# A change to a kernel

A Trainium2 kernel in raw Bass. Each change is traced through the code before it is run; then its result is given, and at the end why.

## The inputs

From the reference program:

~~~python
D_MODEL = 1024
BATCH = 1
SEQ = 1024
DEPTH = 1
CHUNK = 64
Q_BLOCK = 128
HEAD_DIM = 64
SB_HEADS = 8
SW_HEADS = 8
SW_KV_HEADS = 2
SW_GROUP = SW_HEADS // SW_KV_HEADS
SB_WIDTH = SB_HEADS * HEAD_DIM
SW_WIDTH = SW_HEADS * HEAD_DIM
SW_KV_WIDTH = SW_KV_HEADS * HEAD_DIM
MIX_WIDTH = SB_WIDTH + SW_WIDTH
IN_WIDTH = 3 * SB_WIDTH + SW_WIDTH + 2 * SW_KV_WIDTH
IN_SPLITS = [SB_WIDTH, 2 * SB_WIDTH, 3 * SB_WIDTH, 3 * SB_WIDTH + SW_WIDTH,
             3 * SB_WIDTH + SW_WIDTH + SW_KV_WIDTH]
WINDOW = 128
WINDOW_CHUNKS = WINDOW // CHUNK
KV_SPAN = 2 * Q_BLOCK
N_BUCKETS = 32
MAX_DISTANCE = 128
N_EXPERTS = 32
TOP_K = 4
D_FF = 1024
SWIGLU_LIMIT = 7.0
SWIGLU_ALPHA = 1.702
MOE_BLOCK = 128
RMS_EPS = 1e-5
kernel_name = "hybrid_stickbreak_swa_sinks_moe_block"
_drawn_inputs = setup_inputs
def setup_inputs(seed: int = 0) -> dict:
    key = jax.random.key(seed)
    ks = jax.random.split(key, 20)
    f32 = jnp.float32
    n = lambda k, shape, s: (jax.random.normal(k, shape, f32) * s)
    return {
        "x": n(ks[0], (BATCH, SEQ, D_MODEL), 1.0),
        "attn_norm": 1.0 + n(ks[1], (DEPTH, D_MODEL), 0.05),
        "w_in": n(ks[2], (DEPTH, D_MODEL, IN_WIDTH), D_MODEL ** -0.5),
        "b_in": n(ks[3], (DEPTH, IN_WIDTH), 0.02),
        "sb_out_norm": 1.0 + n(ks[4], (DEPTH, SB_WIDTH), 0.05),
        "sw_out_norm": 1.0 + n(ks[5], (DEPTH, SW_WIDTH), 0.05),
        "sinks": n(ks[6], (DEPTH, SW_HEADS), 0.5),
        "rel_bias_table": n(ks[7], (N_BUCKETS, SW_HEADS), 0.5),
        "w_out": n(ks[8], (DEPTH, MIX_WIDTH, D_MODEL), MIX_WIDTH ** -0.5),
        "b_out": n(ks[9], (DEPTH, D_MODEL), 0.02),
        "ffn_norm": 1.0 + n(ks[10], (DEPTH, D_MODEL), 0.05),
        "w_router": n(ks[11], (DEPTH, D_MODEL, N_EXPERTS), D_MODEL ** -0.5),
        "b_router": n(ks[12], (DEPTH, N_EXPERTS), 0.01),
        "w_gate_up": n(ks[13], (DEPTH, N_EXPERTS, D_MODEL, 2 * D_FF), D_MODEL ** -0.5),
        "b_gate_up": n(ks[14], (DEPTH, N_EXPERTS, 2 * D_FF), 0.02),
        "w_down": n(ks[15], (DEPTH, N_EXPERTS, D_FF, D_MODEL), D_FF ** -0.5),
        "b_down": n(ks[16], (DEPTH, N_EXPERTS, D_MODEL), 0.02),
        "final_norm": 1.0 + n(ks[17], (D_MODEL,), 0.05),
    }
def setup_inputs(seed=0):
    import zlib
    import numpy as np
    out = dict(_drawn_inputs(seed))
    spreads = {}
    factors = {'sinks': 6.489, 'b_gate_up': 6.841, 'b_down': 7.836}
    for name, (base, spread) in spreads.items():
        noise = np.random.default_rng([zlib.crc32(name.encode()), seed]).standard_normal(out[name].shape)
        drawn = base * np.exp(spread * noise) if base else spread * noise
        out[name] = __import__('jax').numpy.asarray(drawn.astype(out[name].dtype))
    for name, factor in factors.items():
        out[name] = (out[name] * factor).astype(out[name].dtype)
    return out
~~~

## The kernel

This version passes the check below. Parts that the changes do not touch are left out, as marked.

~~~python
from contextlib import ExitStack
import numpy as np
import concourse.bass as bass
from concourse import mybir
ALU = mybir.AluOpType
ACT = mybir.ActivationFunctionType
AX = mybir.AxisListType
F32 = mybir.dt.float32
F32R = mybir.dt.float32r
BF16 = mybir.dt.bfloat16
I32 = mybir.dt.int32
U32 = mybir.dt.uint32
P = 128
D = 1024
S = 1024
KT = D // P
NT = S // P
HD = 64
NH = 8
FF = 1024
# ... lines 21 to 23 left out
EXTRA = 64
# ... lines 25 to 30 left out
SPAN = 2 * P
# ... lines 32 to 34 left out
QK_CHUNKS, V_CHUNKS = 13, 5
CHUNKS = QK_CHUNKS + V_CHUNKS
W_SLOTS = 4
PAIRS = NH // 2
ORDER = (0, 4, 13, 1, 5, 14, 12, 2, 6, 15, 17, 3, 7, 16, 8, 9, 10, 11)
PAIR_CHUNKS = (3, 6, 10, 14)
FIRST, AHEAD = 3, (4, 4, 4, 3)
V_ORDER = (13, 14, 15, 17, 16)
# ... lines 43 to 48 stand in the diff
C_PAD_ROW = C_TOK_LO + NT
C_HALF = C_PAD_ROW + 2
C_ITEM_NO = C_HALF + 1
C_CODE = C_ITEM_NO + N_OVER
# ... lines 53 to 57 left out
def program(nc, x, attn_norm, w_in, b_in, sb_out_norm, sw_out_norm, sinks, rel_bias_table, w_out, b_out,
# ... lines 59 to 67 left out
    with ExitStack() as ctx:
# ... lines 69 to 83 left out
        ident_b = keep("ident_b", [P, P], BF16)
        causal_b = keep("causal_b", [P, P], BF16)
# ... lines 86 to 94 left out
        sinks_bc = keep("sinks_bc", [P, NH], F32)
        neg_max = keep("neg_max", [P, 2, NH], F32)
        row_sum = keep("row_sum", [P, 2, NH], F32)
# ... lines 98 to 107 left out
        def kb(name, shape, dtype, k):
            return at(name, shape, dtype, k * KB)
# ... lines 110 to 114 left out
        qk_pair = kb("qk_pair", [P, 2, 2, S], F32, 114)
        qk_sw = kb("qk_sw", [P, 5, S], F32, 130)
        v_pair = kb("v_pair", [P, 2, NT, P], F32, 150)
        v_sw = kb("v_sw", [P, NT, P], F32, 158)
        v_t = kb("v_t", [P, 2, 512], F32, 162)
        tA = kb("tA", [P, 2, S], F32, 166)
        tB = kb("tB", [P, 2, S], F32, 174)
        wT = kb("wT", [P, 2, NT, P], F32, 182)
        o_sb = kb("o_sb", [P, NT, 512], F32, 190)
        mix_bc = kb("mix_bc", [P, 2, 512], F32, 110)
        xn = kb("xn", [P, 2, D], F32, 166)
        onehot = kb("onehot", [NE, REL], F32, 174)
        rel_tab = kb("rel_tab", [NE, NH], F32, 176)
        rel_row = kb("rel_row", [NH, REL], F32, 177)
        inb_rows = kb("inb_rows", [CHUNKS, P], F32, 179)
        xt = kb("xt", [P, 3, D], F32, 190)
# ... lines 131 to 138 stand in the diff
        wo_high = kb("wo_high", [P, KT, D], F32R, 18)
        wo_low = kb("wo_low", [P, KT, D], F32R, 50)
        wo_sb = kb("wo_sb", [P, KT, D], F32, 82)
        h2 = kb("h2", [P, D], F32, 82)
        h2T = kb("h2T", [P, KT, P], F32, 86)
# ... lines 144 to 175 left out
        GT = at("GT", [NE, S], F32, Y + 4 * KB)
# ... lines 177 to 189 left out
        bank = ctx.enter_context(nc.psum_tensor("bank", [P, 8, 512], F32))
        ident = cst[:, C_ID:C_ID + P]
        def col(k):
            return st[:, k:k + 1]
# ... lines 194 to 225 left out
        v_done, o_kept = sem("v_done"), sem("o_kept")
        proj_ready, proj_done = sem("proj_ready"), sem("proj_done")
        bias_ready = sem("bias_ready")
        z_ready, ln_done, sum_done = sem("z_ready"), sem("ln_done"), sem("sum_done")
        logw_ready, w_ready = sem("logw_ready"), sem("w_ready")
        wt_psum, wt_done, o_done = sem("wt_psum"), sem("wt_done"), sem("o_done")
# ... lines 232 to 234 left out
        wo_high_ready, wo_split = sem("wo_high_ready"), sem("wo_split")
        mix_high_ready, mix_split = sem("mix_high_ready"), sem("mix_split")
        op_ready, xb_ready, x2_ready, x2_ssq, x2_var, x2_rstd = (
            sem("op_ready"), sem("xb_ready"), sem("x2_ready"), sem("x2_ssq"), sem("x2_var"), sem("x2_rstd"))
# ... lines 239 to 255 left out
        y_ready = sem("y_ready")
        act_passed, dve_passed, pe_passed, sp_passed, pool_passed = (
            sem("act_passed"), sem("dve_passed"), sem("pe_passed"), sem("sp_passed"), sem("pool_passed"))
        fb_ready, fin_sum, fin_ssq, fin_var, fin_rstd, fin_ready = (
# ... lines 260 to 272 stand in the diff
            wide = blocks(u) > 4
            if wide and nxt % 2:
                nxt += 1
            b = nxt % 4
# ... lines 277 to 283 left out
        def z(u):
            n = blocks(u)
            if units[u][2] == "sw":
                return bank[:, u % 2, 0:n * P]
            if n > 4:
                return bank[:, z_bank[u]:z_bank[u] + 2, :].rearrange("p a b -> p (a b)")[:, 0:n * P]
            return bank[:, z_bank[u], 0:n * P]
        HALF_STEPS = 3 * KT
        fill_end, halves_at, at_step = [], {}, 2 * FIRST * HALF_STEPS
        for p in range(PAIRS):
            begin = at_step
            for j in range(16):
                part = range(12) if j < 12 else range(12, 16)
# ... lines 297 to 311 left out
        def add_groups(key, n):
            first_group[key] = len(groups)
            for b in range(0, n, 4):
                groups.append((key, b, min(4, n - b)))
        for n in range(2 * FIRST):
            if v_half(n) is not None:
                add_groups(("v", v_half(n)), 4)
# ... lines 319 to 330 stand in the diff
            return not isinstance(key, int) and key[0] == "mix"
        def groups_through(key):
            n = blocks(key) if isinstance(key, int) else 4
            return first_group[key] + (n + 3) // 4
        def emptied_through(key):
            return sum(not is_mix(g[0]) for g in groups[:groups_through(key)])
        block = ctx.enter_context(nc.Block())
        @block.sync
        def _(sp):
            def load_chunk(at):
# ... lines 341 to 343 left out
                if 8 <= c < 12:
                    for half in range(2):
                        c0 = 1536 + HD * (c - 8 + 4 * half)
                        sp.dma_start(w_st[:, slot, :, HD * half:HD * half + HD],
                                     w_in[:, c0:c0 + HD].rearrange("(k p) f -> p k f", p=P)).then_inc(d_w[slot], 16)
                    return
                c0 = {12: 2048, 17: 2176}.get(c, 128 * c if c < 8 else 1024 + 128 * (c - 13))
                sp.dma_start(w_st[:, slot], w_in[:, c0:c0 + P].rearrange("(k p) f -> p k f", p=P)
                             ).then_inc(d_w[slot], 16)
            for t in range(3):
                sp.dma_start(xt[:, t], x[t * P:(t + 1) * P, :]).then_inc(d_x[t], 16)
                if t == 0:
                    sp.dma_start(cst[:], constants).then_inc(d_const, 16)
                    sp.dma_start(attn_bc[:], attn_norm.to_broadcast([P, D])).then_inc(d_attn, 16)
            small = [
# ... lines 359 to 368 left out
                lambda: sp.dma_start(sinks_bc[:], sinks.to_broadcast([P, NH])).then_inc(d_vb, 16),
# ... lines 370 to 454 left out
            sp.dma_start(final_bc[:], final_norm.rearrange("(a d) -> a d", a=1).to_broadcast([P, D])).then_inc(d_tail, 16)
# ... lines 456 to 463 left out
        def _(pool):
            pool.wait_ge(d_const, 16)
            def rstd(ready, n, done, dst, src):
                pool.wait_ge(ready, n)
                pool.tensor_tensor(dst, src, cst[:, C_HALF:C_HALF + 1], ALU.pow).then_inc(done, 1)
            for t in range(NT):
                rstd(var_done, t + 1, rstd_done, col(16 + t), col(8 + t))
            pool.wait_ge(d_swb, 16)
            pool.wait_ge(rstd_done, NT)
            pool.memset(swbias[0:64, :, 192:256], NEG).then_inc(bias_ready, 1)
            pool.wait_ge(bias_ready, 1)
# ... lines 475 to 488 stand in the diff
            for k in range(2):
                pool.dma_start(acc_dram[S + k * P:S + (k + 1) * P, :], y_sb[:]).then_inc(d_scatter, 16)
            def own(step, ins):
                ins.then_inc(pool_step, 1)
                pool.wait_ge(pool_step, step)
# ... lines 494 to 511 left out
            def add_rows(src, k, parts):
                pool.indirect_dma_start(acc_dram.rearrange("r (q d) -> (r q) d", q=parts), bass.IndirectOffsetOnAxis(
                    ap=scat_idx[:, k:k + 1].bitcast(U32), axis=0), src[:, 0:D // parts], None,
                    compute_op=ALU.add).then_inc(d_scatter, 16)
# ... lines 516 to 566 left out
        def _(pe):
            pe.wait_ge(d_const, 16)
            for t in range(NT):
                pe.wait_ge(xn_done, t + 1)
                for g in range(2):
# ... lines 572 to 577 left out
                    mm.then_inc(xnT_ready, 1)
            pe.wait_ge(d_rel, 32)
            pe.matmul(bank[0:NH, 7, 0:REL], rel_tab[:], onehot[:], start=True, stop=True).then_inc(setup_pe, 1)
# ... lines 581 to 584 left out
            def project_steps(begin, end):
                for step in range(begin, end):
                    c, half, r = step // (2 * HALF_STEPS), step // HALF_STEPS % 2, step % HALF_STEPS
                    n, k = 2 * c + half, r // 3
                    if r == 0:
# ... lines 590 to 594 left out
                        if n >= 1 + early:
                            pe.wait_ge(proj_done, n - early)
                    w_h, w_l = in_high[:, c % 2, k, :], in_low[:, c % 2, k, :]
                    cols = slice(512 * half, 512 * half + 512)
                    a, b = ((w_h, hT_high), (w_l, hT_high), (w_h, hT_low))[r % 3]
                    mm = pe.matmul(bank[:, proj_bank(n), :], a, b[:, k, cols], start=(r == 0), stop=(r == HALF_STEPS - 1))
                    if r == HALF_STEPS - 1:
                        mm.then_inc(proj_ready, 1)
            def wait_group(g):
                if g >= 2:
                    key = groups[g - 2][0]
                    n = sum(is_mix(x[0]) == is_mix(key) for x in groups[:g - 1])
                    if is_mix(key):
                        pe.wait_ge(mix_split, n)
                    else:
                        pe.wait_ge(wt_done, n)
            def turn(key):
# ... lines 612 to 618 stand in the diff
                else:
                    pe.wait_ge(mix_ready, 2 * key[1] + key[2] + 1)
                    src = o_row[:, key[1] % 2, key[2], :]
                for b in range(n):
                    g = first_group[key] + b // 4
                    if b % 4 == 0:
                        wait_group(g)
                    mm = pe.transpose(bank[:, 4 + g % 2, P * (b % 4):P * (b % 4) + P], src[:, P * b:P * b + P], ident)
                    if b % 4 == 3 or b == n - 1:
# ... lines 628 to 676 stand in the diff
                    pe.wait_ge(mix_split, 2 * t + 2)
                    if t == 0:
                        pe.wait_ge(wo_split, KT)
                        pe.wait_ge(logw_ready, SB)
                    else:
                        pe.wait_ge(x2_ready, t)
                for step in steps:
                    k, half = step // 2, step % 2
                    cols = slice(512 * half, 512 * half + 512)
                    m_h, m_l = mix_high[:, t % 2, k, :], mix_low[:, t % 2, k, :]
                    for a, b, first, last in ((m_h, wo_high, k == 0, False), (m_h, wo_low, False, False),
                                              (m_l, wo_high, False, k == KT - 1)):
                        mm = pe.matmul(bank[:, 2 + half, :], a, b[:, k, cols], start=first, stop=last)
                if steps[-1] == 2 * KT - 1:
                    mm.then_inc(op_ready, 1)
            def turn_h2(t, g):
                if g == 0:
                    pe.wait_ge(h2_ready, t + 1)
                if t == 0 and g == 0:
                    pe.wait_ge(d_vb, 48)
                if t >= 1 and g == 0:
                    pe.wait_ge(pos_ready, t)
                if t >= 1 or g >= 1:
                    pe.wait_ge(h2T_ready, 2 * t + g)
                for b in range(4):
                    k = 4 * g + b
                    mm = pe.transpose(bank[:, 7, P * b:P * b + P], h2[:, P * k:P * k + P], ident)
                mm.then_inc(h2T_psum, 1)
            def router(t):
                pe.wait_ge(h2T_ready, 2 * t + 2)
                for k in range(KT):
                    mm = pe.matmul(bank[:, 7, 0:3 * NE], h2T[:, k, :], wrt[:, k:k + 3, :].rearrange("p k e -> p (k e)"),
                                   start=(k == 0), stop=(k == KT - 1))
                mm.then_inc(lg_ready, 1)
            def ranks(t):
                pe.wait_ge(gates_ready, t + 1)
                for s in range(t):
# ... lines 714 to 733 stand in the diff
                    turn(("v", v_half(n)))
            ahead, filled = 0, 2 * FIRST * HALF_STEPS
            for u in range(NU):
                reach = 1 if u >= SB else 3
                while ahead < NU and ahead <= u + (2 if ahead < SB and blocks(ahead) > 4 else 1 if ahead > SB else reach):
                    scores(ahead)
                    ahead += 1
                for m in v_halves_at(u - 1):
                    turn(("v", m))
# ... lines 743 to 757 stand in the diff
            def slots(n, e):
                pe.wait_ge(sel_ready, n + 1)
                for k in range(2):
                    for t in range(NT):
                        mm = pe.matmul(bank[:, 6, 8 * k:8 * k + 6], sel[:, t, P * k:P * k + P],
                                       route[:, t, bass.ds(e, 1), :].rearrange("p a b -> p (a b)"),
                                       start=(t == 0), stop=(t == NT - 1))
                mm.then_inc(slots_psum, 1)
            def turn_rows(n):
                pe.wait_ge(d_gather, 16 * n + 16)
                for b in range(2):
                    for kk in range(4):
                        k = 4 * b + kk
                        mm = pe.transpose(bank[:, 1 + 2 * b, P * kk:P * kk + P], xg[:, 0, P * k:P * k + P], ident)
                    mm.then_inc(xT_psum, 1)
            def turn_extra_rows(n, n_tok):
                with pe.If(n_tok > P):
                    pe.wait_ge(d_gather_over, 16 * n + 16)
                    pe.sem_inc(pe_passed, 1)
                    for k in range(KT):
                        mm = pe.transpose(bank[:, 0, EXTRA * k:EXTRA * k + EXTRA], xg[0:EXTRA, 1, P * k:P * k + P],
                                          cst[0:EXTRA, C_ID:C_ID + EXTRA])
                    mm.then_inc(xo_psum, 1)
# ... lines 781 to 783 left out
            def expert_bias(i, h):
# ... lines 785 to 788 left out
                for g in range(2):
                    c0 = FF * g + HALF * h
                    pe.matmul(bank[:, 2 * h + g, :], pick[:], bias_hl[:, c0:c0 + HALF], start=True, stop=False)
            def hidden(i, h, ks):
                for k in ks:
# ... lines 794 to 800 left out
                    mm.then_inc(unit_used, 1)
# ... lines 802 to 919 left out
        def _(act):
            steps = [0]
            def chain(ins):
                steps[0] += 1
                ins.then_inc(act_step, 1)
                act.wait_ge(act_step, steps[0])
# ... lines 926 to 960 left out
            def empty(key):
                n = blocks(key) if isinstance(key, int) else 4
                for b in range(0, n, 4):
                    g = first_group[key] + b // 4
                    w = min(4, n - b)
                    act.wait_ge(wt_psum, g + 1)
                    src = bank[:, 4 + g % 2, 0:w * P].rearrange("p (k t) -> p k t", k=w)
                    if not isinstance(key, int):
                        m = key[1]
                        p, half = V_ORDER[m // 2] - QK_CHUNKS, m % 2
                        if p >= 2 and p < PAIRS:
                            act.wait_ge(o_done, 16 * (p - 1))
                        dst = v_sw[:, 4 * half:4 * half + 4, :] if p == PAIRS else v_pair[:, p % 2, 4 * half:4 * half + 4, :]
                    else:
                        if b == 0 and key >= 2:
                            act.wait_ge(o_done, key - 1)
                        dst = wT[:, key % 2, b:b + w, :] if key < SB else tD[:, key % 2, 0:w, :]
                    act.copy(dst, src).then_inc(wt_done, 1)
                    if not isinstance(key, int):
                        act.sem_inc(v_done, 1)
# ... lines 981 to 998 left out
            def softplus_tail(u):
                a = tA[:, u % 2, 0:blocks(u) * P]
                act.wait_ge(z_ready, u + 1)
# ... lines 1002 to 1004 left out
                chain(act.activation(a, a, ACT.Exp, scale=-1.0))
                act.activation(a, a, ACT.Ln, bias=1.0).then_inc(ln_done, 1)
            def weights(u):
                i, h, kind = units[u]
                act.wait_ge(logw_ready, u + 1)
                if kind == "sb":
# ... lines 1011 to 1019 stand in the diff
                if part:
                    act.wait_ge(o_row_done, i + 1)
                    src = o_row[:, i % 2, 1]
                else:
                    act.wait_ge(o_kept, SB // 2 - NT + i + 1)
                    if i == 0:
                        act.wait_ge(wo_split, KT)
                    src = o_sb[:, i]
                chain(act.activation(junk[:, 0:512], src, ACT.Square, accum_out=col(24 + n)))
                act.sem_inc(mix_ssq, 1)
            def sink_term(i):
                act.wait_ge(es_in, i + 1)
                act.activation(sw_den[:, 1], sw_den[:, 0], ACT.Exp).then_inc(es_done, 1)
# ... lines 1033 to 1043 left out
            def x2_square(t):
                act.wait_ge(x2_ready, t + 1)
                chain(act.activation(junk[:], x2[:, t % 2], ACT.Square, accum_out=col(t)))
                act.sem_inc(x2_ssq, 1)
            def h2_turned(t, g):
                act.wait_ge(h2T_psum, 2 * t + g + 1)
                if g == 0 and t >= 1:
                    act.wait_ge(lg_ready, t)
                act.copy(h2T[:, 4 * g:4 * g + 4, :], bank[:, 7, :].rearrange("p (k t) -> p k t", k=4)
                         ).then_inc(h2T_ready, 1)
            def soft_gates(t):
                act.wait_ge(ex_in, t + 1)
                act.activation(exl[:], lg[:], ACT.Exp, bias=col(80)).then_inc(ex_done, 1)
            def mix_high_part(t, part):
                g = first_group[("mix", t, part)]
                act.wait_ge(wt_psum, g + 1)
                if t >= 2:
# ... lines 1061 to 1094 stand in the diff
                    act.copy(x_high[:, 4 * b:4 * b + 4, :], bank[:, 1 + 2 * b, :].rearrange("p (k t) -> p k t", k=4)
                             ).then_inc(x_high_ready, 1)
            def extra_rows(n, n_tok):
                with act.If(n_tok > P):
                    act.wait_ge(xo_psum, n + 1)
                    act.copy(xo[:], bank[:, 0, :].rearrange("p (k t) -> p k t", k=KT)).then_inc(xo_ready, 1)
# ... lines 1101 to 1105 left out
            def high_part(i, us):
                for u in us:
                    if u < 2 * KT:
                        act.wait_ge(d_gu[u // 2], 32 * i + 32)
                        src = gu_w[:, u // KT, u % KT, :, :].rearrange("p g f -> p (g f)")
                    else:
                        act.wait_ge(d_dn[u // 2 - KT], 16 * i + 16)
                        src = dn_w[:, u - 2 * KT, :]
                    act.wait_ge(unit_used, UNITS * i + (u + 1))
                    act.copy(w_high[:, u % RING, :], src).then_inc(high_ready, 1)
# ... lines 1116 to 1203 left out
        def _(dve):
            steps = [0]
            def chain(ins):
                steps[0] += 1
                ins.then_inc(dve_step, 1)
                dve.wait_ge(dve_step, steps[0])
# ... lines 1210 to 1215 left out
            def variance(ssq, n, width, dst, src, done):
                dve.wait_ge(ssq, n)
                dve.tensor_scalar(dst, src, 1.0 / width, EPS, ALU.mult, ALU.add).then_inc(done, 1)
            dve.wait_ge(d_attn, 16)
            variance(ssq_done, 1, D, col(8), col(0), var_done)
            def hT_low_part(t):
                for g in range(2):
                    dve.wait_ge(hT_high_done, 2 * t + g + 1)
                    ks, cols = slice(4 * g, 4 * g + 4), slice(P * t, P * t + P)
                    dve.tensor_tensor(hT_low[:, ks, cols], bank[:, 4 + g, :].rearrange("p (k t) -> p k t", k=4),
                                      hT_high[:, ks, cols], ALU.subtract).then_inc(hT_done, 1)
# ... lines 1227 to 1243 left out
            dve.tensor_copy(rel_row[:], bank[0:NH, 7, 0:REL]).then_inc(setup_done, 1)
# ... lines 1245 to 1254 left out
            def stick(u):
# ... lines 1256 to 1259 left out
                if u >= 2:
                    dve.wait_ge(wt_psum, groups_through(u - 2))
                dve.tensor_tensor_scan(tb[:, ::-1], ta[:, ::-1], ta[:, ::-1], 0.0, ALU.add, ALU.max).then_inc(sum_done, 1)
                dve.wait_ge(sum_done, u + 1)
                dve.tensor_tensor(tb, z(u), tb, ALU.subtract).then_inc(logw_ready, 1)
            def keep_out(j):
# ... lines 1266 to 1294 stand in the diff
                                  bank[:, 6, :].rearrange("p (h d) -> p h d", h=NH),
                                  sw_den[:, 3].unsqueeze(2).to_broadcast([P, NH, HD]), ALU.mult
                                  ).then_inc(o_row_done, 1)
            def mix_variance(i, part):
                n = 2 * i + part
                variance(mix_ssq, n + 1, 512, col(24 + n), col(24 + n), mix_var)
            def mix_rows(i, part):
                n = 2 * i + part
                dve.wait_ge(mix_rstd, n + 1)
                if n == 0:
                    dve.wait_ge(d_mix, 32)
                if i >= 2 and part == 0:
                    dve.wait_ge(wt_psum, groups_through(("mix", i - 2, 0)))
                src = o_row[:, i % 2, 1] if part else o_sb[:, i]
                dve.scalar_tensor_tensor(o_row[:, i % 2, part], src, col(40 + n), mix_bc[:, part],
                                         ALU.mult, ALU.mult).then_inc(mix_ready, 1)
            for u in range(SB):
# ... lines 1312 to 1315 left out
                if u >= 4 and u % 2 == 0:
                    keep_out(u // 2 - 2)
            def residual(t):
                dve.wait_ge(op_ready, t + 1)
# ... lines 1320 to 1327 stand in the diff
                    dve.wait_ge(h2T_psum, 2 * t)
                dve.scalar_tensor_tensor(h2[:], x2[:, t % 2], col(64 + t), ffn_bc[:], ALU.mult, ALU.mult
                                         ).then_inc(h2_ready, 1)
            def routing(t):
# ... lines 1332 to 1336 left out
                dve.tensor_scalar(col(80), top8[:, 0:1], -1.0, None, ALU.mult).then_inc(ex_in, 1)
# ... lines 1338 to 1353 left out
                part = [route[:, t, :, 3 + k] for k in range(3)]
# ... lines 1355 to 1362 left out
            def places(t):
                dve.wait_ge(rank_ready, t + 1)
                chain(dve.scalar_tensor_tensor(pos[:, t, :], bank[:, 7, P:P + NE], 1.0, mask_b[:, t, :], ALU.add, ALU.mult))
                chain(dve.tensor_scalar(pos[:, t, :], pos[:, t, :], -1.0, None, ALU.add))
                dve.tensor_copy(GT[:, P * t:P * t + P], bank[0:NE, 7, 2 * P:3 * P]).then_inc(pos_ready, 1)
            def mix_low_part(t, part):
                g = first_group[("mix", t, part)]
                dve.wait_ge(mix_high_ready, 2 * t + part + 1)
# ... lines 1371 to 1413 stand in the diff
            dve.memset(item_tab[:], 0)
            chain(dve.tensor_scalar(first_n[:], cnt[:], float(ITEM), None, ALU.min))
            dve.tensor_copy(item_tab[:, 0:NE], cst[:, C_CODE:C_CODE + NE])
# ... lines 1417 to 1420 left out
            dve.tensor_scalar(bias_raw[:, FF:2 * FF], bias_raw[:, FF:2 * FF], 1.0, None, ALU.add).then_inc(bias_up, 1)
# ... lines 1422 to 1581 left out
    row = np.arange(P)
# ... lines 1583 to 1621 left out
~~~

## The check

Each version is built for the chip and then run in the instruction-level simulator with its race detector on. The run must end, and the outputs must be finite and agree with the reference within bounds. A version can fail by a data race, a semaphore race, a deadlock, NaN or inf, wrong values, a read of memory that it has not written, or a refusal by the build. The simulator fills memory that was never written with NaN and refuses most reads of bytes that still belong to an earlier tile. The race detector takes semaphore waits and drains, with what follows from them, as order. Queue order serves between TensorE's matmuls and transposes, except in the row-tile case below; on another engine it does not order a compute instruction's write after an earlier compute instruction's read, whatever the distance. It also counts as data races, when nothing orders them, two engines on one PSUM bank and 32-partition quadrant, reads included; two matmuls from different row tiles of one tiling mode into one bank and quadrant; and two Pool instructions in which different Q7 cores both read or both write the same 16 partitions, the cores being counted from each operand's start partition. A wait on an engine's compute instruction covers its earlier compute instructions. Most reads of SBUF or PSUM bytes last written under another tensor's name are refused, padding included.

## Change 1, to the kernel above

~~~diff
--- before.py
+++ after.py
@@ -43,6 +43,9 @@
 HALF = 512
 UNITS, RING = 3 * KT, 4
 PARTS = (4, 2)
+BAND = NH // 2
+MIX_TURN = 2 * BAND
+LAST = BAND * (NT - 1) + 20
 C_ID, C_CAUSAL, C_TRI, C_IOTA = 0, P, 2 * P, 3 * P
 C_TOK_HI = C_IOTA + P
 C_TOK_LO = C_TOK_HI + NT
@@ -131,8 +134,8 @@
         attn_bc = kb("attn_bc", [P, D], F32, 202)
         swbias = kb("swbias", [P, NH, SPAN], F32, 114)
         x2 = kb("x2", [P, 2, D], F32, 122)
-        tD = kb("tD", [P, 2, 2, P], F32, 150)
-        tC = kb("tC", [P, 4, SPAN], F32, 162)
+        tD = kb("tD", [P, 2, 4, P], F32, 150)
+        tC = kb("tC", [P, 2, 2 * SPAN], F32, 162)
         mix_high = kb("mix_high", [P, 2, KT, P], F32R, 166)
         mix_low = kb("mix_low", [P, 2, KT, P], F32R, 174)
         o_row = kb("o_row", [P, 2, 2, 512], F32, 182)
@@ -260,13 +263,17 @@
             sem("fb_ready"), sem("fin_sum"), sem("fin_ssq"), sem("fin_var"), sem("fin_rstd"), sem("fin_ready"))
         units = [(i, 2 * p + a, "sb") for p in range(PAIRS) for i in range(NT) for a in range(2)]
         SB = len(units)
-        units += [(i, h, "sw") for i in range(NT) for h in range(NH)]
+        units += [(i, j, "sw") for i in range(NT) for j in range(BAND)]
         NU = len(units)
-        def sw_unit(i, h):
-            return SB + NH * i + h
+        STEPS = NU - SB
+        def sw_last(i):
+            return SB + BAND * i + BAND - 1
+        def tile_at(step, after):
+            t, rest = divmod(step - after, BAND)
+            return t if rest == 0 and 0 <= t < NT else None
         def blocks(u):
             i, _, kind = units[u]
-            return i + 1 if kind == "sb" else min(i + 1, 2)
+            return i + 1 if kind == "sb" else 2 * min(i + 1, 2)
         z_bank, prev = [], []
         holder, nxt = [-1] * 4, 0
         for u in range(SB):
@@ -319,12 +326,14 @@
         for u in range(NU):
             for m in v_halves_at(u - 1):
                 add_groups(("v", m), 4)
+            if tile_at(u - SB, MIX_TURN) is not None:
+                for part in range(2):
+                    add_groups(("mix", tile_at(u - SB, MIX_TURN), part), 4)
             add_groups(u, blocks(u))
-            if u >= SB and (u - SB) % NH == 5 and u - SB >= NH:
+        for step in range(STEPS, LAST):
+            if tile_at(step, MIX_TURN) is not None:
                 for part in range(2):
-                    add_groups(("mix", (u - SB) // NH - 1, part), 4)
-        for part in range(2):
-            add_groups(("mix", NT - 1, part), 4)
+                    add_groups(("mix", tile_at(step, MIX_TURN), part), 4)
         def proj_bank(n):
             return 6 if n < 2 * FIRST and n % 2 else 7
         def is_mix(key):
@@ -475,14 +484,15 @@
             pool.memset(swbias[64:128, :, 0:64], NEG).then_inc(bias_ready, 1)
             pool.wait_ge(bias_ready, 2)
             pool.wait_ge(d_bout, 32)
-            for t in range(NT + 1):
+            for t in range(NT + 2):
                 if t < NT:
                     for n in range(2 * t, 2 * t + 2):
                         rstd(mix_var, n + 1, mix_rstd, col(40 + n), col(24 + n))
+                if t >= 2:
+                    rstd(x2_var, t - 1, x2_rstd, col(64 + t - 2), col(56 + t - 2))
+                if t < NT:
                     pool.wait_ge(d_x2[t % 2], 16 * (t // 2 + 1))
                     pool.tensor_tensor(x2[:, t % 2], x2[:, t % 2], bout_bc[:], ALU.add).then_inc(xb_ready, 1)
-                if t >= 1:
-                    rstd(x2_var, t, x2_rstd, col(64 + t - 1), col(56 + t - 1))
             pool.wait_ge(op_ready, NT)
             pool.memset(y_sb[:], 0.0).then_inc(y_ready, 2)
             pool.wait_ge(y_ready, 2)
@@ -612,7 +622,7 @@
                 n = blocks(key) if isinstance(key, int) else 4
                 if isinstance(key, int):
                     pe.wait_ge(w_ready, key + 1)
-                    src = tB[:, key % 2, :] if key < SB else tC[:, key % 4, :]
+                    src = tB[:, key % 2, :] if key < SB else tC[:, key % 2, :]
                 elif key[0] == "v":
                     pe.wait_ge(proj_done, 2 * ORDER.index(V_ORDER[key[1] // 2]) + key[1] % 2 + 1)
                     src = v_t[:, key[1] % 2]
@@ -628,49 +638,53 @@
                         mm.then_inc(wt_psum, 1)
             def scores(u):
                 i, h, kind = units[u]
-                if kind == "sb":
-                    p = h // 2
-                    if u % 16 == 0:
-                        pe.wait_ge(proj_done, 2 * PAIR_CHUNKS[p])
-                    q, k, r0, k0 = qk_pair[:, p % 2, 0], qk_pair[:, p % 2, 1], HD * (h % 2), 0
-                else:
-                    if u == SB:
-                        pe.wait_ge(proj_done, 2 * CHUNKS)
-                    q, k, r0, k0 = qk_sw[:, h % 4], qk_sw[:, 4], HD * (h // 4), max(i - 1, 0) * P
                 if prev[u] >= 0:
                     pe.wait_ge(logw_ready, prev[u] + 1)
                 cols, out_z = blocks(u) * P, z(u)
+                if kind == "sw":
+                    if u == SB:
+                        pe.wait_ge(proj_done, 2 * CHUNKS)
+                    k0, n = max(i - 1, 0) * P, cols // 2
+                    rows = slice(HD * (h // 2), HD * (h // 2) + HD)
+                    for a in range(2):
+                        mm = pe.matmul(out_z[:, n * a:n * a + n], qk_sw[rows, 2 * (h % 2) + a, i * P:i * P + P],
+                                       qk_sw[rows, 4, k0:k0 + n], start=True, stop=True)
+                    mm.then_inc(z_ready, 1)
+                    return
+                p = h // 2
+                if u % 16 == 0:
+                    pe.wait_ge(proj_done, 2 * PAIR_CHUNKS[p])
+                q, k, r0 = qk_pair[:, p % 2, 0], qk_pair[:, p % 2, 1], HD * (h % 2)
                 for c0 in range(0, cols, 512):
                     n = min(512, cols - c0)
-                    causal = kind == "sb" and c0 + n == cols
-                    mm = pe.matmul(out_z[:, c0:c0 + n], q[r0:r0 + HD, i * P:i * P + P],
-                                   k[r0:r0 + HD, k0 + c0:k0 + c0 + n], start=True, stop=not causal)
-                if kind == "sb":
-                    mm = pe.matmul(out_z[:, P * i:P * i + P], ident_b[:], causal_b[:], start=False, stop=True)
-                mm.then_inc(z_ready, 1)
+                    pe.matmul(out_z[:, c0:c0 + n], q[r0:r0 + HD, i * P:i * P + P],
+                              k[r0:r0 + HD, c0:c0 + n], start=True, stop=c0 + n < cols)
+                pe.matmul(out_z[:, P * i:P * i + P], ident_b[:], causal_b[:], start=False, stop=True).then_inc(z_ready, 1)
             def values(u):
                 i, h, kind = units[u]
                 pe.wait_ge(wt_done, emptied_through(u))
-                n = blocks(u)
-                if kind == "sb":
-                    p, j = h // 2, u // 2
-                    if u % 16 == 0:
-                        pe.wait_ge(v_done, 2 * (V_ORDER.index(QK_CHUNKS + p) + 1))
-                    if u % 2 == 0 and j >= 1:
-                        pe.wait_ge(o_kept, j)
-                    out_o = bank[:, 6, HD * (h % 2):HD * (h % 2) + HD]
-                else:
+                if kind == "sw":
                     if u == SB:
                         pe.wait_ge(o_kept, SB // 2)
                     if h == 0 and i >= 1:
                         pe.wait_ge(o_row_done, i)
-                    out_o = bank[:, 6, HD * h:HD * h + HD]
+                    n = blocks(u) // 2
+                    for a in range(2):
+                        c0, k0 = HD * (2 * h + a), HD * (h // 2)
+                        for b in range(n):
+                            mm = pe.matmul(bank[:, 6, c0:c0 + HD], tD[:, u % 2, n * a + b, :],
+                                           v_sw[:, i - n + 1 + b, k0:k0 + HD], start=(b == 0), stop=(b == n - 1))
+                    mm.then_inc(o_done, 1)
+                    return
+                n = blocks(u)
+                p, j, c0 = h // 2, u // 2, HD * (h % 2)
+                if u % 16 == 0:
+                    pe.wait_ge(v_done, 2 * (V_ORDER.index(QK_CHUNKS + p) + 1))
+                if u % 2 == 0 and j >= 1:
+                    pe.wait_ge(o_kept, j)
                 for b in range(n):
-                    if kind == "sb":
-                        lhs, rhs = wT[:, u % 2, b, :], v_pair[:, p % 2, b, HD * (h % 2):HD * (h % 2) + HD]
-                    else:
-                        lhs, rhs = tD[:, u % 2, b, :], v_sw[:, i - n + 1 + b, HD * (h // 4):HD * (h // 4) + HD]
-                    mm = pe.matmul(out_o, lhs, rhs, start=(b == 0), stop=(b == n - 1))
+                    mm = pe.matmul(bank[:, 6, c0:c0 + HD], wT[:, u % 2, b, :], v_pair[:, p % 2, b, c0:c0 + HD],
+                                   start=(b == 0), stop=(b == n - 1))
                 mm.then_inc(o_done, 1)
             def project(t, steps):
                 if steps[0] == 0:
@@ -714,20 +728,31 @@
                     pe.matmul(bank[:, 7, P:P + NE], ones_b[:], mask_b[:, s, :], start=(s == 0), stop=False)
                 pe.matmul(bank[:, 7, P:P + NE], tri_b[:], mask_b[:, t, :], start=(t == 0), stop=True)
                 pe.transpose(bank[0:NE, 7, 2 * P:3 * P], gates[:, t, :], ident).then_inc(rank_ready, 1)
-            def out_stage(t, h):
-                if 2 <= t < NT + 2 and h < 7:
-                    project(t - 2, range(2 + 2 * h, 4 + 2 * h))
-                if 3 <= t < NT + 3 and h in (1, 2):
-                    turn_h2(t - 3, h - 1)
-                if 3 <= t < NT + 3 and h == 4:
-                    router(t - 3)
-                if 1 <= t < NT + 1 and h == 5:
-                    turn(("mix", t - 1, 0))
-                    turn(("mix", t - 1, 1))
-                if 1 <= t < NT + 1 and h == 7:
-                    project(t - 1, range(2))
-                if 3 <= t < NT + 3 and h == 7:
-                    ranks(t - 3)
+            def before_turn(step):
+                t = tile_at(step, MIX_TURN)
+                if t is not None:
+                    turn(("mix", t, 0))
+                    turn(("mix", t, 1))
+                for j in range(1, 4):
+                    t = tile_at(step, 9 + j)
+                    if t is not None:
+                        project(t, range(4 * j, 4 * j + 4))
+            def after_values(step):
+                t = tile_at(step, 16)
+                if t is not None:
+                    turn_h2(t, 0)
+                t = tile_at(step, 17)
+                if t is not None:
+                    turn_h2(t, 1)
+                t = tile_at(step, 9)
+                if t is not None:
+                    project(t, range(4))
+                t = tile_at(step, 17)
+                if t is not None:
+                    router(t)
+                t = tile_at(step, 19)
+                if t is not None:
+                    ranks(t)
             project_steps(0, 2 * FIRST * HALF_STEPS)
             for n in range(2 * FIRST):
                 if v_half(n) is not None:
@@ -743,15 +768,18 @@
                 if u < SB:
                     project_steps(filled, fill_end[u])
                     filled = fill_end[u]
+                else:
+                    before_turn(u - SB)
                 turn(u)
                 if u >= 1:
                     values(u - 1)
                 if u >= SB:
-                    out_stage((u - SB) // NH, (u - SB) % NH)
-            values(NU - 1)
-            for t in range(NT, NT + 3):
-                for h in range(NH):
-                    out_stage(t, h)
+                    after_values(u - SB)
+            for step in range(STEPS, LAST):
+                before_turn(step)
+                if step == STEPS:
+                    values(NU - 1)
+                after_values(step)
             for s in range(NT):
                 mm = pe.matmul(bank[:, 6, 0:NE], ones_b[:], mask_b[:, s, :], start=(s == 0), stop=(s == NT - 1))
             mm.then_inc(rank_ready, 1)
@@ -1011,9 +1039,12 @@
                     a = tB[:, u % 2, 0:blocks(u) * P]
                     act.activation(a, a, ACT.Exp).then_inc(w_ready, 1)
                 else:
-                    a = tC[:, u % 4, 0:blocks(u) * P]
-                    chain(act.activation(a, a, ACT.Exp, bias=neg_max[:, i % 2, h:h + 1],
-                                         accum_out=row_sum[:, i % 2, h:h + 1]))
+                    n = blocks(u) * P // 2
+                    for k in range(2):
+                        a, c = tC[:, u % 2, n * k:n * k + n], 2 * h + k
+                        ins = act.activation(a, a, ACT.Exp, bias=neg_max[:, i % 2, c:c + 1],
+                                             accum_out=row_sum[:, i % 2, c:c + 1])
+                    chain(ins)
                     act.sem_inc(w_ready, 1)
             def mix_square(i, part):
                 n = 2 * i + part
@@ -1061,34 +1092,43 @@
                     act.wait_ge(op_ready, t - 1)
                 act.copy(mix_high[:, t % 2, 4 * part:4 * part + 4, :], bank[:, 4 + g % 2, :].rearrange("p (k t) -> p k t", k=4)
                          ).then_inc(mix_high_ready, 1)
-            def out_stage(t, h):
-                if t == 0:
-                    if h == 0:
+            def out_stage(step):
+                if step < 4:
+                    if step == 0:
                         act.wait_ge(d_wo, 32)
-                    act.copy(wo_high[:, h], wo_sb[:, h]).then_inc(wo_high_ready, 1)
-                if 1 <= t < NT + 1 and h == 0:
-                    sink_term(t - 1)
-                if 1 <= t < NT + 1 and h == 2:
-                    mix_square(t - 1, 0)
-                    mix_square(t - 1, 1)
-                if 3 <= t < NT + 3 and h in (2, 3):
-                    h2_turned(t - 3, h - 2)
-                if 3 <= t < NT + 3 and h == 5:
-                    soft_gates(t - 3)
-                if 1 <= t < NT + 1 and h == 6:
-                    mix_high_part(t - 1, 0)
-                    mix_high_part(t - 1, 1)
-                if 2 <= t < NT + 2 and h == 7:
-                    x2_square(t - 2)
+                    for k in range(2 * step, 2 * step + 2):
+                        act.copy(wo_high[:, k], wo_sb[:, k]).then_inc(wo_high_ready, 1)
+                t = tile_at(step, BAND)
+                if t is not None:
+                    sink_term(t)
+                t = tile_at(step, 5)
+                if t is not None:
+                    mix_square(t, 0)
+                t = tile_at(step, 6)
+                if t is not None:
+                    mix_square(t, 1)
+                t = tile_at(step, MIX_TURN)
+                if t is not None:
+                    mix_high_part(t, 0)
+                    mix_high_part(t, 1)
+                t = tile_at(step, 14)
+                if t is not None:
+                    x2_square(t)
+                t = tile_at(step, 17)
+                if t is not None:
+                    h2_turned(t, 0)
+                    h2_turned(t, 1)
+                t = tile_at(step, 18)
+                if t is not None:
+                    soft_gates(t)
             for u in range(SB, NU):
                 weights(u)
                 if u > SB:
                     empty(u - 1)
-                out_stage((u - SB) // NH, (u - SB) % NH)
+                out_stage(u - SB)
             empty(NU - 1)
-            for t in range(NT, NT + 3):
-                for h in range(NH):
-                    out_stage(t, h)
+            for step in range(STEPS, LAST):
+                out_stage(step)
             def x_high_part(n):
                 for b in range(2):
                     act.wait_ge(xT_psum, 2 * n + (b + 1))
@@ -1266,29 +1306,31 @@
                 dve.wait_ge(o_done, 2 * j + 2)
                 p, i = j // NT, j % NT
                 dve.tensor_copy(o_sb[:, i, P * p:P * p + P], bank[:, 6, 0:P]).then_inc(o_kept, 1)
-            def window(u):
-                i, h, _ = units[u]
-                n = blocks(u) * P
-                tc = tC[:, u % 4, 0:n]
+            def band(u):
+                i, j, _ = units[u]
+                n = blocks(u) * P // 2
                 dve.wait_ge(z_ready, u + 1)
                 if u == SB:
                     dve.wait_ge(bias_ready, 2)
                     dve.wait_ge(v_done, 2 * V_CHUNKS)
-                if u >= SB + 4:
-                    dve.wait_ge(wt_psum, groups_through(u - 4))
-                m = neg_max[:, i % 2, h:h + 1]
-                chain(dve.tensor_tensor_reduce(tc, z(u), swbias[:, h, SPAN - n:SPAN], 1.0, sinks_bc[:, h:h + 1],
-                                               ALU.add, ALU.max, m))
+                if u >= SB + 2:
+                    dve.wait_ge(wt_psum, groups_through(u - 2))
+                for a in range(2):
+                    h, cols = 2 * j + a, slice(n * a, n * a + n)
+                    ins = dve.tensor_tensor_reduce(tC[:, u % 2, cols], z(u)[:, cols], swbias[:, h, SPAN - n:SPAN], 1.0,
+                                                   sinks_bc[:, h:h + 1], ALU.add, ALU.max, neg_max[:, i % 2, h:h + 1])
+                chain(ins)
+                m = neg_max[:, i % 2, 2 * j:2 * j + 2]
                 dve.tensor_scalar(m, m, -1.0, None, ALU.mult).then_inc(logw_ready, 1)
             def sw_sinks(i):
-                dve.wait_ge(logw_ready, sw_unit(i, 7) + 1)
+                dve.wait_ge(logw_ready, sw_last(i) + 1)
                 dve.tensor_tensor(sw_den[:, 0], sinks_bc[:], neg_max[:, i % 2], ALU.add).then_inc(es_in, 1)
             def sw_rows(i):
                 dve.wait_ge(es_done, i + 1)
-                dve.wait_ge(w_ready, sw_unit(i, 7) + 1)
+                dve.wait_ge(w_ready, sw_last(i) + 1)
                 chain(dve.tensor_tensor(sw_den[:, 2], sw_den[:, 1], row_sum[:, i % 2], ALU.add))
                 chain(dve.reciprocal(sw_den[:, 3], sw_den[:, 2]))
-                dve.wait_ge(o_done, sw_unit(i, 7) + 1)
+                dve.wait_ge(o_done, sw_last(i) + 1)
                 if i >= 2:
                     dve.wait_ge(wt_psum, groups_through(("mix", i - 2, 1)))
                 dve.tensor_tensor(o_row[:, i % 2, 1].rearrange("p (h d) -> p h d", h=NH),
@@ -1320,8 +1362,9 @@
                 dve.wait_ge(xb_ready, t + 1)
                 rows = x2[:, t % 2].rearrange("p (h d) -> p h d", h=2)
                 dve.tensor_tensor(rows, bank[:, 2:4, :], rows, ALU.add).then_inc(x2_ready, 1)
+            def x2_variance(t):
+                variance(x2_ssq, t + 1, D, col(56 + t), col(t), x2_var)
             def normed(t):
-                variance(x2_ssq, t + 1, D, col(56 + t), col(t), x2_var)
                 dve.wait_ge(x2_rstd, t + 1)
                 if t >= 1:
                     dve.wait_ge(d_h2, 16 * t)
@@ -1371,43 +1414,54 @@
                 ks = slice(4 * part, 4 * part + 4)
                 dve.tensor_tensor(mix_low[:, t % 2, ks, :], bank[:, 4 + g % 2, :].rearrange("p (k t) -> p k t", k=4),
                                   mix_high[:, t % 2, ks, :], ALU.subtract).then_inc(mix_split, 1)
-            def out_stage(t, h):
-                if t == 0:
-                    dve.wait_ge(wo_high_ready, h + 1)
-                    dve.tensor_tensor(wo_low[:, h], wo_sb[:, h], wo_high[:, h], ALU.subtract).then_inc(wo_split, 1)
-                    if h == 0:
-                        keep_out(SB // 2 - 1)
-                if 1 <= t < NT + 1 and h == 0:
-                    sw_sinks(t - 1)
-                if 3 <= t < NT + 3 and h == 0:
-                    normed(t - 3)
-                if 1 <= t < NT + 1 and h == 1:
-                    sw_rows(t - 1)
-                if t >= 4 and h == 0:
-                    places(t - 4)
-                if 1 <= t < NT + 1 and h == 3:
-                    mix_variance(t - 1, 0)
-                    mix_variance(t - 1, 1)
-                if 1 <= t < NT + 1 and h == 4:
-                    mix_rows(t - 1, 0)
-                    mix_rows(t - 1, 1)
-                if 3 <= t < NT + 3 and h == 5:
-                    routing(t - 3)
-                if 1 <= t < NT + 1 and h == 6:
-                    mix_low_part(t - 1, 0)
-                    mix_low_part(t - 1, 1)
-                if 2 <= t < NT + 2 and h == 7:
-                    residual(t - 2)
+            def out_stage(step):
+                if step == 0:
+                    keep_out(SB // 2 - 1)
+                if step < 4:
+                    for k in range(2 * step, 2 * step + 2):
+                        dve.wait_ge(wo_high_ready, k + 1)
+                        dve.tensor_tensor(wo_low[:, k], wo_sb[:, k], wo_high[:, k], ALU.subtract).then_inc(wo_split, 1)
+                t = tile_at(step, 20)
+                if t is not None:
+                    places(t)
+                t = tile_at(step, BAND)
+                if t is not None:
+                    sw_sinks(t)
+                t = tile_at(step, 5)
+                if t is not None:
+                    sw_rows(t)
+                t = tile_at(step, 6)
+                if t is not None:
+                    mix_variance(t, 0)
+                    mix_variance(t, 1)
+                t = tile_at(step, 7)
+                if t is not None:
+                    mix_rows(t, 0)
+                    mix_rows(t, 1)
+                t = tile_at(step, MIX_TURN)
+                if t is not None:
+                    mix_low_part(t, 0)
+                    mix_low_part(t, 1)
+                t = tile_at(step, 13)
+                if t is not None:
+                    residual(t)
+                t = tile_at(step, 14)
+                if t is not None:
+                    x2_variance(t)
+                t = tile_at(step, 15)
+                if t is not None:
+                    normed(t)
+                t = tile_at(step, 18)
+                if t is not None:
+                    routing(t)
             keep_out(SB // 2 - 2)
-            window(SB)
+            band(SB)
             for u in range(SB, NU):
                 if u + 1 < NU:
-                    window(u + 1)
-                out_stage((u - SB) // NH, (u - SB) % NH)
-            for t in range(NT, NT + 3):
-                for h in range(NH):
-                    out_stage(t, h)
-            places(NT - 1)
+                    band(u + 1)
+                out_stage(u - SB)
+            for step in range(STEPS, LAST + 1):
+                out_stage(step)
             dve.wait_ge(rank_ready, NT + 1)
             chain(dve.tensor_copy(cnt[:], bank[:, 6, 0:NE]))
             dve.memset(item_base[:], 0.0)
~~~

### Trace

1. The diff, in order.
- Constants: `BAND` = 4, `MIX_TURN` = 8, `LAST` = 4*7+20 = 48.
- `tD` grows from 2 to 4 KiB (150 to 154). `tC` becomes [P,2,512], still 162 to 166.
- Units: SB = 64, then 32 two-head units, NU = 96, STEPS = 32. `sw_last`, `tile_at` and doubled `blocks`.
- `groups`: the two mix groups of tile t move before unit step 4t+8.
- - Pool: `x2_rstd` of t-2 now follows the two `mix_rstd` of t, and still precedes `xb_ready` of t.
- PE: `turn` reads `tC[:, key % 2]`. `scores` and `values` do two heads. `before_turn` and `after_values` replace `out_stage`.
- ACT: two Exps per unit, stages by step.
- DVE: `band` replaces `window`, `x2_variance` is split off, stages by step, and the tail runs to 48.

2. Are the heads mapped correctly? `load_chunk` puts head c-8 in rows 0-63 and head c-8+4 in rows 64-127. Unit j reads rows `HD * (h // 2)` and slot `2 * (h % 2) + a`. For j=0 that is heads 0,1; j=1 gives heads 2,3; j=2 has rows 64 and slots 0,1, heads 4,5; j=3 gives heads 6,7. K and V use `h // 2` as KV head, right for groups of four. The output column `HD * (2 * h + a)` agrees.

3. Shapes. Tile 0: blocks = 2, n = 128 per head, `swbias` columns 128:256. `tC` columns 0:256 are written and two transposes read them. `tD` blocks 0 and 1 are filled and `n * a + b` reads 0 and 1. Tile 7: blocks = 4, z spans exactly 512 fp32, one 2 KiB bank, with k0 = 768; the V blocks are 6 and 7. Nothing is read unwritten.

4. Does the second `start=True` in one bank damage the first head? The Trainium skill's PSUM page says that it clears bits, not data, over the bank. In `scores` each head is one finished matmul. In `values` the loop over b ends before the next a begins. Both score matmuls use the same 64-row tile. The row tile changes only with the unit; the neighbour unit uses the other bank, and reuse waits `logw_ready` for `prev[u]`. The lines filling `prev` for these units are left out and unchanged.

5. Does larger `tD` hit live `v_pair`? `v_pair` slot 0 is 150-154, slot 1 is 154-158. Pair 3 reads slot 1 only, and `tD` stays in slot 0. For key 64 ACT waits `o_done` 63, far past pair 2. Reuse: key waits key-1, so `values(key-2)` has finished with that slot. Whether a left-out declaration occupies 152-154 cannot be told.

6. Two `tC` slots instead of four. `band(u)` waits `groups_through(u - 2)`. DVE issues `band(u+1)` at step u, needing turn u-1, which PE did a step earlier. Its z comes from `scores(u+1)`, which precedes `turn(u)`. No cycle. The first two bands overwrite `v_t` after `v_done` 10, and those increments follow `wt_psum` waits.

7. Statistics slots, written again two tiles later. `neg_max` of tile 2 is first written by `band(SB+8)` at DVE step 7. ACT's reads of tile 0 are covered by `w_ready` 68, waited in `sw_rows(0)` at step 5. DVE's own read in `sw_sinks(0)` needs more than queue order; `es_done` is waited, and ACT had waited `es_in`. That closes it. ACT writes `row_sum` of tile 2 after `logw_ready` from that band, behind the chained `sw_rows(0)`. Inside `band`, `chain(ins)` on the second reduce covers the first before the negation. ACT's second Exp is chained before `w_ready`, covering its first.

8. Group order. PE at step 8: mix 0, mix 1, unit SB+8; the list is built the same way. Mix 0 waits for SB+6 emptied (ACT step 7). Mix 1 waits for SB+7, emptied at ACT step 8 after `weights(SB+8)`. That band was issued at DVE step 7 and its scores at PE step 7. Then `turn(SB+8)` waits `mix_split` for mix 0. ACT reaches `mix_high_part` after `empty`, and DVE reaches `mix_low_part` after `band(SB+9)`, whose scores precede PE's mix turn. No cycle.

9. A middle chain, tile t.
- `sw_sinks` 4t+4, `sw_rows` 4t+5, variance 4t+6, `mix_rows` 4t+7, PE turn 4t+8.
- Project runs range(4) after values at 4t+9, then 4..7, 8..11, 12..15 before turns at 4t+10 to 4t+12: all 16 once, in order.
- Project of t waits `x2_ready` t, from residual(t-1) at DVE step 4t+9. Before it there stands `sw_rows(t+1)`, needing values of unit step 4t+7, which PE did at 4t+8. No cycle.
- `values` of the first unit of tile i, at PE step 4i+1, waits `sw_rows(i-1)` at DVE 4i+1, which needs only values done at PE 4i. Closed likewise.
- `mix_high` reuse waits `op_ready` t-1. `mix_low` has no own wait, but residual(t-2), at 4t+5, waited the same count before 4t+8.

10. Could Pool's order deadlock? For t it waits `mix_var` of t (DVE 4t+6), then `x2_var` t-1, posted by `x2_variance(t-2)` at 4t+6 as well, after the mix variances. ACT does `mix_square(t,1)` before `x2_square(t-2)` there. `normed(t-2)` at 4t+7 gets its rstd before Pool waits for the reload of slot t%2. The add is needed at 4t+13, and mix rstd of t+1 only at 4t+11. Iterations 8 and 9 serve x2 tiles 6 and 7. The SP lines are left out, but the order residual(t), normed(t), residual(t+1) is kept.

11. Bank 7. `turn_h2(t,0)` at 4t+16 waits `pos_ready` t, from `places(t-1)` at DVE 4t+16, needing ranks at PE 4t+15. `turn_h2(t,1)` at 4t+17 waits for ACT's copy of half 0 at ACT step 4t+17, before project and router, so ACT is not held. Its weights come from a band issued one step before. Router waits `h2T_ready` 2t+2. Routing and `soft_gates` at 4t+18 exchange `ex_in` and `ex_done`; ranks at 4t+19 wait `gates_ready`.

12. Start and tail. DVE step 0 runs `band(SB+1)`, then `keep_out(31)`, needing `values(63)` at PE's step 0, which follows only `turn(SB)`; `values(SB)` then waits `o_kept` 32. Eight `wo` rows split in steps 0 to 3, before `mix_square` waits for them. In the tail mix(6,1) at step 32 waits `empty(NU - 1)`, which ACT issues before its tail. `values(95)` is issued at step 32 and `sw_rows(7)` runs at 33. Ranks(7) is 47, inside range(32,48); `places(7)` is 48, inside DVE's LAST + 1.

13. Weighing. No fault is found. The riskiest new access is `band` writing `tC[:, u % 2]` with half the former slots, closed by `dve.wait_ge(wt_psum, groups_through(u - 2))`. Next is the wider `tD`, held within dead `v_pair` slot 0. The residual doubt is in unseen placements and SP waits. The forecast is a pass.

Verdict before the run: it passes the check (chance of passing: 85 in 100).

### Result

The version passed the check. It also gave the right result on a Trainium2 chip.

## Why change 1 passed

A near version failed with a data race:

~~~text
PsumBankConflict: PSUM bank conflict (core 0): PE WRITE(bank) and the earlier PE WRITE(bank) both use PSUM bank 0, partitions 0-31, and nothing orders them: the earlier instruction is PE instruction #1654 and engine PE is only synchronized with PE instructions through #1644. PSUM collision: two Tensor Engine matmuls from different row tiles (stationary operands at SBUF partitions 0 and 64, tiling mode 64x128) write the same PSUM bank quadrant (partitions 0-127 and 0-127) without ordering. The PE array runs different row tiles of one tiling mode concurrently; on trn2 this is NRT error 1004 (PSUM_COLLISION) at 4 or more fp32 columns per matmul and silently wrong sums at 1-2 columns.
[cut]
~~~

From that version to this one (the hunks that bear on the fault; 3 others are left out):

~~~diff
--- before.py
+++ after.py
@@ -646,7 +646,7 @@
                         pe.wait_ge(proj_done, 2 * CHUNKS)
                     k0, n = max(i - 1, 0) * P, cols // 2
+                    rows = slice(HD * (h // 2), HD * (h // 2) + HD)
                     for a in range(2):
-                        rows = slice(HD * a, HD * a + HD)
-                        mm = pe.matmul(out_z[:, n * a:n * a + n], qk_sw[rows, h, i * P:i * P + P],
+                        mm = pe.matmul(out_z[:, n * a:n * a + n], qk_sw[rows, 2 * (h % 2) + a, i * P:i * P + P],
                                        qk_sw[rows, 4, k0:k0 + n], start=True, stop=True)
                     mm.then_inc(z_ready, 1)
~~~

The place that could most easily break is `scores`. It now writes two heads of one unit into one PSUM bank, `bank[:, u % 2, 0:n * P]`, with no wait between the two matmuls.

What keeps it right is `rows = slice(HD * (h // 2), HD * (h // 2) + HD)`, set once before `for a in range(2)`. Both matmuls of a unit contract over the same 64 partitions, so they share a row tile and TensorE queue order serves. The heads differ by slot instead, `2 * (h % 2) + a`. The row tile changes only between units, which sit in alternate banks; `pe.wait_ge(logw_ready, prev[u] + 1)` guards reuse, though the lines that fill `prev` for these units are left out.

The near version set `rows = slice(HD * a, HD * a + HD)` inside the loop, so one unit wrote one bank from partitions 0 and then 64. Its message says that: stationary operands at 0 and 64, mode 64x128, bank 0, instruction #1654 unordered because PE is synchronized only through #1644. The pair is likely the a=0 and a=1 matmuls of an even unit.

The deciding rule is in the check's text and the message. The Trainium skill's PSUM page agrees: different row tiles may not access one bank at the same time.

The trace in hindsight. The forecast was right. Step 4 decided it: "Both score matmuls use the same 64-row tile", with neighbour units in the other bank.
Step 9 is false in "needs only values done at PE 4i": `sw_rows(i-1)` also waits `es_done` i, `w_ready` and, for i-1 >= 2, `wt_psum`. ACT and PE supply these no later than step 4i, so no cycle follows.
Step 12 is false in "follows only turn(SB)": at that step PE also issues `scores(SB+1)` first, since `ahead` 65 needs u = 64.
Step 13 named `tC` as the riskiest access; the near version broke in `scores`.
Steps 4, 5 and 10 leaned on left-out lines: `prev`, placements near 152-154, SP waits. The pass settles these for the simulator, and the right chip result supports it.

To carry over. When two matmuls of one tiling mode with 64-row operands are merged into one PSUM bank and quadrant without a wait or an explicit drain between them, check that both operands start at the same partition, and that a change of row tile in that mode comes only with another bank or quadrant, or a wait or an explicit drain.
